# A change to a kernel

A Trainium2 kernel in Tile. Each change is traced through the code before it is run; then its result is given, and at the end why.

## The inputs

From the reference program:

~~~python
D_MODEL = 1024
BATCH = 1
SEQ = 1024
DEPTH = 1
DEC_BATCH = 8
DEC_SEQ = 4
PAST_LEN = 8192
PAGE_SIZE = 128
A_WIDTH = D_MODEL // 2
A_GROUPS = 4
A_GROUP_DIM = A_WIDTH // A_GROUPS
CHUNK = 128
B_HEADS = 8
HEAD_DIM = 64
B_WIDTH = B_HEADS * HEAD_DIM
KV_HEADS = 2
GQA = B_HEADS // KV_HEADS
BLOCK = 64
N_SELECT = 16
WINDOW = 512
CMP_HIDDEN = HEAD_DIM
N_KV_SLOTS = 6
N_PAGED_SLOTS = 4
QBLOCK = 128
D_FF = ((8 * D_MODEL // 3) + 127) // 128 * 128
CONV_W = 3
EPS = 1e-6
NEG = -1e30
FORCE_SCORE = 1e4
PAD_POS = -(2 ** 30)
KV_COLS = N_KV_SLOTS * KV_HEADS * HEAD_DIM
IN_COLS = 2 * A_WIDTH + B_WIDTH + KV_COLS + 3 * B_HEADS + 2 * D_MODEL
SPLIT_IDX = (2 * A_WIDTH, 2 * A_WIDTH + B_WIDTH, 2 * A_WIDTH + B_WIDTH + KV_COLS,
             2 * A_WIDTH + B_WIDTH + KV_COLS + 3 * B_HEADS)
kernel_name = "hybrid_gmlp_nsa_convffn_adaln_step"
~~~

The reference program's inputs, by name, type and shape:

~~~text
x_prompt: float32 [1, 1024, 1024]
x_sample: float32 [8, 4, 1024]
cache_kv: float32 [1, 640, 128, 4, 2, 64]
state_kv_win: float32 [1, 8, 512, 2, 2, 64]
state_ffn_conv: float32 [1, 8, 2, 5632]
page_table: int32 [8, 64]
c_prompt: float32 [1, 1024]
c_sample: float32 [8, 1024]
w_ada: float32 [1, 1024, 6144]
b_ada: float32 [1, 6144]
g_norm1: float32 [1, 1024]
w_in: float32 [1, 1024, 4376]
ln_v_g: float32 [1, 512]
ln_v_b: float32 [1, 512]
w_spatial: float32 [1, 4, 128, 128]
b_spatial: float32 [1, 4, 128]
cmp_pe: float32 [1, 2, 64, 64]
cmp_w1: float32 [1, 2, 64, 64, 64]
cmp_b1: float32 [1, 2, 64]
cmp_w2: float32 [1, 2, 64, 64]
cmp_b2: float32 [1, 2, 64]
w_branch_a: float32 [1, 512, 1024]
w_branch_b: float32 [1, 512, 1024]
w_out: float32 [1, 1024, 1024]
g_norm2: float32 [1, 1024]
w_up: float32 [1, 1024, 5632]
w_conv: float32 [1, 3, 5632]
b_conv: float32 [1, 5632]
w_down: float32 [1, 2816, 1024]
g_final: float32 [1024]
~~~

## The kernel

This version passes the check below. Parts that the changes do not touch are left out, as marked.

~~~python
from contextlib import ExitStack
import concourse.bass as bass
import concourse.tile as tile
from concourse import mybir
F32 = mybir.dt.float32
F32R = mybir.dt.float32r
BF = mybir.dt.bfloat16
I32 = mybir.dt.int32
AF = mybir.ActivationFunctionType
OP = mybir.AluOpType
AX = mybir.AxisListType
PSUM = bass.MemoryType.PSUM
R = 1056
NP = 1024
CH = ((0, 384), (384, 768), (768, 1056))
HR, HB = 528, 264
# ... lines 17 to 29 left out
class TP:
# ... lines 31 to 33 left out
    def __call__(self, shape, dt=F32, tag=None, bufs=None):
        TP.count += 1
        kw = {"name": f"t{TP.count}"}
        if tag is not None:
# ... lines 38 to 42 left out
def step_kernel(tc, A):
# ... lines 44 to 46 left out
    def mm(out, lhsT, rhs, start, stop, skip=False):
        m, n = lhsT.shape[-1], rhs.shape[-1] if len(rhs.shape) == 2 else rhs.shape[-1] * rhs.shape[-2]
        spent[0] += n * m * 4 / 128 if lhsT.dtype == F32 else n
        return pe.matmul(out, lhsT, rhs, start=start, stop=stop, skip_group_check=skip)
# ... lines 51 to 53 left out
    def behind(ins):
        queue = ExitStack()
        for i in ins:
            queue.enter_context(tc.issue_after(i.ins))
        return queue
    def new_pool(name, side=None):
        kw = {} if side is None else {"side": side}
# ... lines 61 to 77 left out
    S = new_pool("slots")
    NS = 24
    def slot(dt=F32):
        return S([128, R], dt, "S", NS)
# ... lines 82 to 113 left out
    def mask_steps(tmpi):
# ... lines 115 to 118 left out
        def part(shift, mask):
# ... lines 120 to 131 left out
        p_t, p_b4, p_g, p_h = part(2, 3), part(5, 3), part(0, 3), part(4, 1)
        p_raw, p_q = part(0, 127), part(2, 31)
# ... lines 134 to 169 left out
    W = new_pool("weights", "right")
    wq, RAWS = sync, 4
    R1 = new_pool("r1", "right")
    R0 = new_pool("r0")
    hblk = R1([32, 2, 64])
# ... lines 175 to 179 left out
    cT = R0([128, 8, 9])
    sync.dma_start(cT, A["cT"])
    X = R0([128, 8, R])
    xs = [X[:, k] for k in range(8)]
    def x_load(c):
        a, b = CH[c]
# ... lines 186 to 194 left out
    th = R0([128, 8, 9])
    act.activation(th, cT, AF.Tanh, scale=0.5)
    act.activation(R0([128, 1]), ones, AF.Sqrt)
# ... lines 198 to 200 left out
    WP = 524
    def ada_load(ch, raw, per, queue):
        tiles = []
        for p0 in range(0, 8, per):
            t = raw()
            queue.dma_start(t, A["w_ada"][ch][:, p0 * 512:(p0 + per) * 512])
            tiles.append(t)
        return tiles
    def ada_chunk(ch, tiles, per, own, bank, bank2):
        ps = bank()
# ... lines 211 to 221 left out
        dve.tensor_tensor(mod[:, ch * 4:ch * 4 + 4], v[:, :, 0:9],
                          bada[:, ch * 4:ch * 4 + 4, None].to_broadcast([128, 4, 9]), op=OP.add)
    def mod_scale(which, norm, f=0, n=8):
        m = C([128, n, 9])
        dve.tensor_scalar(m, mod[:, which * 8 + f:which * 8 + f + n], 1.0, None, op0=OP.add)
        dve.tensor_tensor(m, m, g123[:, norm, f:f + n, None].to_broadcast([128, n, 9]), op=OP.mult)
        return m
    def row_sums(pv, ts):
        w = ts[0].shape[1]
        for i in range(-(-w // 128)):
            n = min(128, w - 128 * i)
            for k, t in enumerate(ts):
                m = mm(pv[0:n, i:i + 1], t[:, 128 * i:128 * i + n], ones, k == 0, k == len(ts) - 1)
        return m
    def rstd_rows(acc, a, b, pv=None):
        w = b - a
        m1 = None
        if pv is None:
            pv = pT()
            m1 = row_sums(pv, [acc])
# ... lines 242 to 244 left out
        full = w // 128
        dve.tensor_scalar(v[:, 0:full], pv[:, 0:full], 1.0 / 1024, EPS, op0=OP.mult, op1=OP.add)
        if full < nt:
            n = w - 128 * full
            dve.tensor_scalar(v[0:n, full:nt], pv[0:n, full:nt], 1.0 / 1024, EPS, op0=OP.mult, op1=OP.add)
        y = newton_rsqrt(v, 4)
        ys.append(y)
        pr = pU()
        for i in range(nt):
            n = min(128, w - 128 * i)
            m2 = pe.transpose(pr[:, 128 * i:128 * i + n], y[0:n, i:i + 1].to_broadcast([n, 128]), ident[0:n, 0:n])
        return pr[:, 0:w], m1, m2
    roots, ys = [], []
# ... lines 258 to 260 left out
        act.activation(t, v, AF.Sqrt)
        dve.reciprocal(y, t)
        dve.tensor_tensor(t, y, v, op=OP.mult)
        dve.scalar_tensor_tensor(t, t, -0.5, y, op0=OP.mult, op1=OP.mult)
        roots.append(dve.scalar_tensor_tensor(y, t, 1.5, y, op0=OP.add, op1=OP.mult))
        return y
    def modulate(t, f, scale, shift, a, b, eng=dve):
        e = min(b, NP) - a
        act.activation(t[:, 0:e], t[:, 0:e], AF.Identity, scale=scale[:, f, 0:1], bias=shift[:, f, 0:1])
        if b > NP:
            ts = t[:, e:b - a].rearrange("p (b t) -> p b t", t=4)
            eng.tensor_tensor(ts, ts, scale[:, f, 1:9, None].to_broadcast([128, 8, 4]), op=OP.mult)
            eng.tensor_tensor(ts, ts, shift[:, f, 1:9, None].to_broadcast([128, 8, 4]), op=OP.add)
    def split(t, hi, lo):
# ... lines 275 to 289 stand in the diff
        act.copy(RB[:, a:b], rstd_rows(None, a, b, pv)[0])
    def x_mult(c):
# ... lines 292 to 299 stand in the diff
        split(raw, hi, lo)
# ... lines 301 to 316 stand in the diff
        return part
    def ada_turn(part):
        for _ in part:
            pass
    B1 = mod[:, 0:8]
    hh, hl = [], []
    for k in range(8):
        hh.append(slot(F32R))
        hl.append(slot(F32R))
    A1 = []
    scale_of = lambda k: A1[k // 4][:, k % 4, 0:1]
    shift_of = lambda k: B1[:, k, 0:1]
    def g_tile(k, a, b):
        t, hi = xs[k][:, a:b], hh[k][:, a:b]
        act.activation(hi, t, AF.Copy, scale=scale_of(k))
        return dve.scalar_tensor_tensor(hl[k][:, a:b], t, scale_of(k), hi.bitcast(F32), op0=OP.mult, op1=OP.subtract)
    def h_tile(k, a, b):
        e = min(b, NP)
        t, hi, lo = xs[k][:, a:b], hh[k][:, a:b], hl[k][:, a:b]
        tp = t[:, 0:e - a]
        if k % 3 == 2:
            pool.tensor_tensor(tp, tp, RB[:, a:e], op=OP.mult)
            act.activation(tp, tp, AF.Identity, scale=scale_of(k), bias=shift_of(k))
        else:
            dve.scalar_tensor_tensor(tp, tp, scale_of(k), RB[:, a:e], op0=OP.mult, op1=OP.mult)
            if e == b:
                act.activation(hi, t, AF.Identity, scale=1.0, bias=shift_of(k))
                return dve.scalar_tensor_tensor(lo, t, shift_of(k), hi.bitcast(F32), op0=OP.add, op1=OP.subtract)
            act.activation(tp, tp, AF.Identity, scale=1.0, bias=shift_of(k))
        act.copy(hi, t)
        return (pool if k % 3 == 2 else dve).tensor_tensor(lo, t, hi.bitcast(F32), op=OP.subtract)
    def sample_columns():
        v = X[:, :, NP:R]
        w = hs[:, 0:256].rearrange("p (k c) -> p k c", k=8)
        w4 = hs[:, 0:256].rearrange("p (k b t) -> p k b t", k=8, t=4)
        dve.tensor_tensor(w, v, RB[:, None, NP:R].to_broadcast([128, 8, 32]), op=OP.mult)
# ... lines 353 to 364 stand in the diff
            for tt in tts:
                x0 = tt * 128
                if k == 0:
                    banks[tt] = pA()[:, 0:262]
# ... lines 369 to 386 stand in the diff
        act.copy(out, ps[0:out.shape[0]])
        return out
    def key_out(tt):
        n, rk = min(128, R - tt * 128), kept[tt]
        dve.tensor_copy(G[0:n, tt, 12:18], rk[:, 256:262])
        pool.dma_start(A["o_rows"][0][tt * 128:tt * 128 + n], rk[:, 0:256])
    def turn_keys(tt):
        v = kept[tt][:, 0:256].rearrange("p (s h e d) -> p s h e d", s=2, h=2, e=2)
        for be in range(2):
            for dh in range(2):
# ... lines 397 to 454 stand in the diff
    with behind([last]):
        dve.tensor_scalar(ptab, ptab, 0, 639, op0=OP.max, op1=OP.min)
    for i in range(4):
        sync.dma_start(w1s[i][:, 0:1024], A["w1"][:, i * 8:(i + 1) * 8].rearrange("p d c -> p (d c)"))
    pec = R1([128, 32, 2])
    act.dma_start(pec, A["pe"])
    w2 = C2([128, 2, 64])
    dve.memset(w2, 0.0)
    for s in range(2):
        act.dma_start(w2[64 * s:64 * s + 64, s], A["w2"][64 * s:64 * s + 64])
    b1 = C2([128, 1])
    act.dma_start(b1, A["b1"])
    b2k = C2([128, 1])
    for h in range(2):
        act.dma_start(b2k[64 * h:64 * h + 64], A["b2"][0:64])
    b2v = C2([128, 2, 64])
    act.dma_start(b2v, bass.AP(tensor=A["b2"].tensor, offset=A["b2"].offset + 64, ap=[[0, 128], [0, 2], [1, 64]]))
    wq = act
    def weights_t(src, K):
        hi, lo = [], []
        for p0 in range(0, K, 4):
            n = min(4, K - p0)
            a, b = wload(src[:, p0 * 128:(p0 + n) * 128], n * 128)
            for i in range(n):
                hi.append(a[:, i * 128:(i + 1) * 128])
                lo.append(b[:, i * 128:(i + 1) * 128])
        return hi, lo
    def products(w, xh, xl, a, b, evac, behind=(), bank=pA):
        ps = bank()[:, 0:b - a]
        K = len(xh)
        for k in reversed(range(K)):
            with ExitStack() as queue:
                for step, ins in behind:
                    if K - 1 - k >= step:
                        queue.enter_context(tc.issue_after(ins.ins))
# ... lines 490 to 493 left out
    def dense(src, K, xh, xl, evac, load_weights=weights_t):
        w = load_weights(src, K)
        for a, b in CH:
# ... lines 497 to 502 left out
    def rows(ch, steps=[(tt, k) for tt in range(9) for k in range(8)]):
        hi, lo, full = [], [], [x[:, 262 * i:262 * i + 262] for x in raws[-4:] for i in range(2)]
        for a, b in wr:
            for i in range(2):
                hi.append(a[:, i * 262:(i + 1) * 262])
                lo.append(b[:, i * 262:(i + 1) * 262])
        banks = {}
        steps = [(8, k) for k in range(8)] + [s for s in steps if s[0] < 3] + [(8, 8)] + [s for s in steps if 3 <= s[0] < 8]
        for tt, k in steps:
# ... lines 512 to 514 left out
            if k == 0:
                banks[tt] = pA()[:, 0:262]
            ps = banks[tt]
            if tt == 8:
                if k < 8:
                    mm(ps[32 * (k % 4):32 * (k % 4) + 32], hs[:, 32 * k:32 * k + 32], full[k], k < 4, k >= 4)
                    if k == 7:
                        part = slot()[:, 0:262]
                        dve.tensor_copy(part, ps)
                    continue
                ps = pA()[:, 0:262]
                mm(ps, rep, part, True, True)
            else:
                mm(ps, hh[k][:, x0:x0 + 128], hi[k], k == 0, False)
                mm(ps, hh[k][:, x0:x0 + 128], lo[k], False, False)
                mm(ps, hl[k][:, x0:x0 + 128], hi[k], False, k == 7)
            if k < 7:
                continue
            ps = ps[c0 - x0:128]
            dve.tensor_copy(G[0:n, tt, 6 * ch:6 * ch + 6], ps[:, 256:262])
            if ch < 2:
                if ch == 0 and tt in VD:
                    dve.tensor_copy(vn[tt][:, ch * 256:(ch + 1) * 256], ps[:, 0:256])
                else:
                    act.copy(vn[tt][:, ch * 256:(ch + 1) * 256], ps[:, 0:256])
                if ch == 1:
                    act.activation(vn[tt], vn[tt], AF.Gelu_apprx_tanh)
                continue
            rk = R1([128, 262], F32, "rk", 9)[0:n, 0:256]
            act.copy(rk, ps[:, 0:256])
            pool.dma_start(A["o_rows"][1][c0:c0 + n], rk)
            if tt == 8:
                dve.tensor_copy(vs_new[0:32], rk)
            next(masks, None)
    KC, VC = slot(), slot()
    kc_of = lambda b: KC[:, b * 128:(b + 1) * 128]
    vc_of = lambda b: VC[:, b * 128:(b + 1) * 128]
    def w1(d, s):
        return w1s[d // 8][:, (d % 8) * 128 + 64 * s:(d % 8) * 128 + 64 * s + 64]
    b1t = C2([128, 1])
    pages, starts, freed = ([], [], []), [], {}
    def load_pages(items, after=None, share=(1, 4, 6), depth=2):
        for n in range(0, len(items), 4):
            i = items[n][2]
            own = 2 if share == "pool" and n == 12 else int(len(starts) % 8 in share) if share != "pool" else 0
            queue, kind = ((sync, mybir.EngineType.SP), (act, mybir.EngineType.Activation),
                           (pool, mybir.EngineType.Pool))[own]
            before = pages[own]
            def load():
                return nc.values_load_multi_w_load_instructions(
                    ptab[i // 64:i // 64 + 1, i % 64:i % 64 + 4], engines=[kind],
                    min_val=0, max_val=639, skip_runtime_bounds_check_because="the table was clamped on chip")[1]
            with ExitStack() as order:
                if len(before) >= depth:
                    order.enter_context(tc.issue_after(before[-depth].ins))
                if own and after is not None:
                    order.enter_context(tc.issue_after(after.ins))
                rs = load()
            for (dst, src, _), r in zip(items[n:n + 4], rs):
                d = queue.dma_start(dst, src[bass.ds(r, 1)].rearrange("g p c -> p (g c)"))
# ... lines 575 to 580 left out
    def compress_load(n):
        b, half = n // 2, n % 2
        home = "a"
        st = PG([128, 32, 256], F32, "st", 1)
        load_pages([(st[:, i], A["pcmp"], b * 64 + half * 32 + i) for i in range(32)], freed.get(home),
                   (1, 4, 6) if n < 4 else (1,))
        paged[n] = st, home
    def compress(n):
        if n not in paged:
            compress_load(n)
        st, home = paged.pop(n)
        ps = pU()
        for d in range(32):
            for s in range(2):
                m = mm(ps[64 * s:64 * s + 64, 0:128], w1(d, s),
# ... lines 596 to 598 left out
        return n, ps, home
    def compress_act(n, ps, home):
        g = small(128, "pa", 3).rearrange("p (h c) -> p h c", h=2)
        freed[home] = act.activation(g.rearrange("p h n -> p n h"), ps[:, 0:128].rearrange("p (n h) -> p n h", h=2),
                                     AF.Gelu_apprx_tanh, bias=b1t)
        hidden.append((n, g))
    def compress_end(m=None, bank=None):
        n, g = hidden.pop()
        b, half = n // 2, n % 2
        q0 = 64 * half
        pt = (bank or (pT if n >= 14 else pU))()
        with behind([m] if m else []):
            for h in range(2):
                mm(pt[64 * h:64 * h + 64, 0:64], w2[:, 0], g[:, h], True, True)
            for h in range(2):
                mm(pt[q0:q0 + 64, 64 + 64 * h:128 + 64 * h], g[:, h], w2[:, 1], True, True)
        with tc.high_priority() if n >= 14 else ExitStack():
            dve.tensor_scalar(kc_of(b)[:, 64 * half:64 * half + 64], pt[:, 0:64], b2k, None, op0=OP.add)
            dve.tensor_tensor(vc_of(b)[q0:q0 + 64], pt[q0:q0 + 64, 64:192],
                              b2v[q0:q0 + 64].rearrange("p h d -> p (h d)"), op=OP.add)
    xc = R1([128, 32, 2, 33])
    xb = xc[:, :, :, 0:32].rearrange("p d s (n h) -> p d s n h", h=2)
# ... lines 621 to 628 stand in the diff
    for _ in masks:
        pass
    ints.release()
    wr = rows_weights(0)
    first = compress(0)
    kcb = C2([128, 2, 16])
    dve.memset(kcb, 0.0)
    vcb = C2([128, 4, 128])
    dve.memset(vcb, 0.0)
    ps = pU()
    for d in range(32):
        for s in range(2):
            mm(ps[64 * s:64 * s + 64, 0:33], w1(d, s), xc[:, d, s], d == 0, d == 31)
    dve.tensor_tensor(b1t, ps[:, 32:33], b1, op=OP.add)
    gp = R1([128, 32])
    act.activation(gp.rearrange("p (h n) -> p n h", h=2), ps[:, 0:32].rearrange("p (n h) -> p n h", h=2),
                   AF.Gelu_apprx_tanh, bias=b1t)
# ... lines 646 to 653 left out
    vt = R1([32, 64])
    dve.tensor_tensor(vt, pt[0:32, 0:64], b2v[0:32, 0], op=OP.add)
    for j in range(4):
        dve.tensor_tensor(vcb[32 * j:32 * j + 32, j].rearrange("p (h d) -> p h d", h=2),
                          vt[:, None, :].to_broadcast([32, 2, 64]), hblk, op=OP.mult)
    compress_act(*first)
    compress_load(1)
    R1.release()
    RV = new_pool("rv", "right")
    RV2 = new_pool("rv2", "right")
    vn = [RV([128, 512]) for _ in range(8)] + [RV([32, 512])]
# ... lines 665 to 681 left out
    for g in range(4):
        dve.tensor_tensor(wsps[:, g], wsp4[:, g, None, :].to_broadcast([32, 8, 4]),
# ... lines 684 to 689 left out
    wr = rows_weights(1)
# ... lines 691 to 695 left out
    for tt in range(9):
# ... lines 697 to 703 left out
    for tt in range(9):
# ... lines 705 to 710 left out
    act.activation(G[:, 0:8], G[:, 0:8], AF.Tanh, scale=0.5)
    act.activation(G[0:32, 8], G[0:32, 8], AF.Tanh, scale=0.5)
# ... lines 713 to 717 left out
    for j in range(4):
        u = slot()
        dense(A["w_t"][j], 8, hh, hl,
              lambda a, b, ps, u=u: act.activation(u[:, a:b], ps, AF.Gelu_apprx_tanh))
        for s in range(3):
# ... lines 723 to 725 left out
            if s < 2:
                for i in range(4):
                    mm(ps[:, 128 * i:128 * i + 128], vn[4 * s + i][:, 128 * j:128 * j + 128], wsp[:, j], True, True)
                dve.tensor_tensor(tmp.rearrange("p (i t) -> p i t", t=128),
                                  ps.rearrange("p (i t) -> p i t", t=128),
                                  bsp[:, j, None, :].to_broadcast([128, 4, 128]), op=OP.add)
            else:
                mm(ps[:, 0:32], vn[8][:, 128 * j:128 * j + 128], wsps[:, j].rearrange("p b t -> p (b t)"), True, True)
                dve.tensor_tensor(tmp[:, 0:32].rearrange("p (b t) -> p b t", t=4),
                                  ps[:, 0:32].rearrange("p (b t) -> p b t", t=4),
                                  bsp[:, j, None, 0:4].to_broadcast([128, 8, 4]), op=OP.add)
# ... lines 737 to 752 left out
    def blocks(gr, bank):
# ... lines 754 to 756 left out
        dve.tensor_tensor(gt, pt[:, 0:24].rearrange("p (b h) -> p b h", h=8),
                          head01[:, None, :].to_broadcast([128, 3, 8]), op=OP.mult)
# ... lines 759 to 761 left out
        ps = bank()
# ... lines 763 to 769 left out
        act.activation(p, ps[:, 0:128], AF.Exp, bias=nm, accum_out=su)
# ... lines 771 to 813 left out
    quarter = lambda ts, k0, c: [tuple(t[:, c:c + HQ] for t in (hh[k], hl[k])) for k in range(k0, k0 + 4)]
    B11, B12, B21, B22 = quarter(hh, 0, 0), quarter(hh, 0, HQ), quarter(hh, 4, 0), quarter(hh, 4, HQ)
    T2, T3, T4 = ([(TR([128, HQ], F32R), TR([128, HQ], F32R)) for _ in range(4)] for _ in range(3))
    f32 = lambda x: (x[0].bitcast(F32), x[1].bitcast(F32))
    sum_tile = lambda i: TR([128, 512], F32, f"sum{i}", 1)
    def parts_into(x, hi, lo):
        act.copy(hi, x)
        dve.tensor_tensor(lo, x, hi.bitcast(F32), op=OP.subtract)
    def sums_of(k):
        (h11, l11), (h12, l12), (h21, l21), (h22, l22) = (f32(x[k]) for x in (B11, B12, B21, B22))
        t = slot()
# ... lines 825 to 836 left out
    def last_sums():
        t = slot()
# ... lines 839 to 845 left out
    def weight_parts(x):
        hi, lo = (W([128, WP], F32R, tag, 4)[:, 0:512] for tag in ("hi", "lo"))
        split(x, hi, lo)
        return [[t[:, c:c + 128] for c in range(0, 512, 128)] for t in (hi, lo)]
    def quarter_products(w, x, ps, first, last):
        for k in range(4):
            hi, lo = x[k]
            mm(ps, w[0][k], hi, first and k == 0, False, not (first and last))
            mm(ps, w[0][k], lo, False, False, not (first and last))
            mm(ps, w[1][k], hi, False, last and k == 3, not (first and last))
    rest = [tuple(t[:, 2 * HQ:R] for t in (hh[k], hl[k])) for k in range(8)]
    def raw_weights(items):
        raws = []
        for j, c in items:
            raws.append(W([128, WP], F32, "raw", RAWS)[:, 0:512])
            pool.dma_start(raws[-1], A["w_t"][j][:, c:c + 512])
        return raws
    def pair_load(m, n):
        return raw_weights(((m, 0), (n, 0), (n, 512), (m, 512)))
    def plain_output(raws, ev, between):
        out = slot()
        banks = [pA()[:, 0:b - a] for a, b in CH]
        for half in range(2):
            w = weight_parts(raws[half])
            for (a, b), ps in zip(CH, banks):
# ... lines 871 to 876 left out
    def pair(raws, ev, closing=False):
        a11, a21, a22, a12 = raws
        g, t = slot(), slot()
        first, second, third = slice(0, HQ), slice(HQ, 2 * HQ), slice(2 * HQ, R)
        plain = [pA()[:, 0:R - 2 * HQ] for _ in range(2)]
        X, S, Z = pA()[:, 0:HQ], pT()[:, 0:HQ], pT()[:, 0:HQ]
        add = lambda o, x, y: dve.tensor_tensor(o, x, y, op=OP.add)
# ... lines 884 to 941 left out
    def gate(o, x):
        act.activation(o, x, AF.Tanh, scale=0.5)
    def scaled(o, x):
        act.mul(o, x, 0.125)
    def copied(o, x):
        if o is not x:
            act.copy(o, x)
    def query(j, q):
        for h in range(2):
            dve.tensor_copy(QB[64 * h:64 * h + 64, :, h, :, j],
                            q[64 * h:64 * h + 64, NP:R].rearrange("p (b t) -> p b t", t=4))
# ... lines 953 to 957 left out
    def key(j, kr):
        kr_of.append(kr)
        dve.tensor_copy(k_new[:, j], kr[:, NP:R])
        pool.dma_start(A["o_k"][j], kr)
        if j == 1:
            for b in range(8):
                pool.dma_start(A["o_wsk"][b][:, 508:512], kr[:, NP + 4 * b:NP + 4 * b + 4])
# ... lines 965 to 969 left out
    PAIR = [(6, 7)] + [(10 + 2 * i, 11 + 2 * i) for i in range(8)] + [(9, 8)]
    raws = pair_load(*PAIR[0])
    for i in range(10):
        fn, ev, base = ((query, scaled, 4) if i < 1 else (merge_gate, gate, 10) if i < 9 else
                        (key, lambda o, x: act.copy(o, x), 8))
        work = pair(raws, ev, i == 9)
# ... lines 976 to 981 left out
        if i < 9:
            raws = pair_load(*PAIR[i + 1])
        out = next(work)
        for x, j in sorted(zip(out, PAIR[i]), key=lambda p: p[1]):
# ... lines 986 to 991 left out
    def key_tiles(j):
        k0, k1 = slot(F32R), slot(F32R)
        l0, l1 = slot(F32R), KX([128, NP], F32R) if j else slot(F32R)
        f = kr_of[j][:, 0:NP]
        for h, k, l in ((0, k0, l0), (1, k1, l1)):
            own, other = slice(64 * h, 64 * h + 64), slice(64 - 64 * h, 128 - 64 * h)
            act.copy(k[own, 0:NP], f[own])
            act.copy(k[other, 0:NP], f[own])
            dve.tensor_tensor(l[own, 0:NP], f[own], k[own, 0:NP].bitcast(F32), op=OP.subtract)
            dve.tensor_copy(l[other, 0:NP], l[own, 0:NP].bitcast(F32))
        KH.append((k0, k1))
        KL.append((l0, l1))
    def queries(i, l, qf=None):
        c0 = 128 * i
        qs = slot(F32R)
        if qf is None:
            dve.tensor_copy(qs[0:1, 0:1], l[0:1, 0:1].bitcast(F32))
        for j in range(4):
            q = qf[:, 128 * j:128 * j + 128] if qf is not None else qt[j][:, c0:c0 + 128]
# ... lines 1011 to 1016 left out
    qf = slot()[:, 0:512]
    fourteen = freed["a"]
    with behind([fourteen]):
# ... lines 1020 to 1026 left out
    W.release()
# ... lines 1028 to 1030 left out
    qt = [slot() for _ in range(4)]
    VV = [slot(), slot()]
    with behind([fourteen]):
# ... lines 1034 to 1042 left out
    def page_buffer():
        n = len(uses)
        uses.append(None)
        assert n < 4 or uses[n - 4] is not None
# ... lines 1047 to 1050 left out
    def near_scores(gr):
        use, st, _ = page_buffer()
# ... lines 1053 to 1058 left out
        ps = pM()
# ... lines 1060 to 1072 left out
        act.activation(s, s, AF.Exp, bias=nm, accum_out=su)
# ... lines 1074 to 1088 left out
    def near_values(gr):
        use, wv, pst = near.pop(gr)
# ... lines 1091 to 1103 left out
    def sel_scores(n):
# ... lines 1105 to 1109 left out
        use, st, after = page_buffer()
# ... lines 1111 to 1120 left out
        ps = pM()
        for c in reversed(range(4)):
            mm(ps[32 * c:32 * c + 32], qb, st[:, c, :, 0:128], True, True)
        dve.tensor_tensor(s[:, 0:512].rearrange("p (n i) -> p n i", i=64), ps.rearrange("p (n i) -> p n i", i=64),
                          MB[:, b, 8 * u:8 * u + 8, None].to_broadcast([128, 8, 64]), op=OP.add)
        dve.tensor_reduce(nm4[:, u:u + 1], s[:, 0:w], axis=AX.X, op=OP.max, negate=True)
        act.activation(s[:, 0:w], s[:, 0:w], AF.Exp, bias=nm4[:, u:u + 1], accum_out=s4[:, u:u + 1])
# ... lines 1128 to 1152 left out
    def sel_merge(b):
# ... lines 1154 to 1164 left out
        act.activation(f, nm4, AF.Exp, scale=-1.0, bias=nM)
# ... lines 1166 to 1184 left out
    def ada_late():
        ch = next(ada_next)
        use, st, _ = page_buffer()
        st = st.rearrange("p a b c -> p (a b c)")
        for p0 in (0, 2048):
            sync.dma_start(st[:, p0:p0 + 2048], A["w_ada"][ch][:, p0:p0 + 2048])
        part = ada_chunk(ch, [st], 8, lambda: R3([128, 544], F32, "su", 2)[:, 0:512], pM, pM)
        uses[use] = next(part)
        return part
# ... lines 1194 to 1197 left out
    def qtile(i):
# ... lines 1199 to 1201 left out
        ps = pM()
# ... lines 1203 to 1206 left out
        dve.tensor_tensor(s, ps[:, 0:128].rearrange("p (a n) -> p a n", n=16),
                          cmpadd[:, i, None, :].to_broadcast([128, 8, 16]), op=OP.add)
        m = R3([128, 8], F32, "cm", 4)
        dve.tensor_reduce(m, s, axis=AX.X, op=OP.max)
        dve.tensor_tensor(s, s, m[:, :, None].to_broadcast([128, 8, 16]), op=OP.subtract)
        act.activation(s, s, AF.Exp)
        dve.tensor_tensor(s, s, cmp01[:, i, None, :].to_broadcast([128, 8, 16]), op=OP.mult)
# ... lines 1214 to 1219 left out
        dve.tensor_tensor(s, s, z[:, :, None].to_broadcast([128, 8, 16]), op=OP.mult)
# ... lines 1221 to 1231 left out
    def scores(n, branch, heads):
# ... lines 1233 to 1236 left out
        ps = pD()
        L = 128 * nk
        w = L if len(heads) == 2 else L // 2
        for c in range(2):
            h = heads[c % len(heads)]
            hd = 4 * h + j
            k0 = 128 * first + (0 if len(heads) == 2 else c * w)
            last = len(heads) == 2 or c == 1
            edge = branch == 1 and i >= 4 and c == 0
            o = ps[:, c, 0:w]
            mm(o, qs[:, hd * 128:hd * 128 + 128], KH[branch][h][:, k0:k0 + w], True, False)
            mm(o, qs[:, hd * 128:hd * 128 + 128], KL[branch][h][:, k0:k0 + w], False, not (last or edge))
            if last:
# ... lines 1250 to 1252 left out
        P = slot()
        if len(heads) == 2:
            dve.tensor_reduce(m4[:, branch], ps[:, :, 0:w], axis=AX.X, op=OP.max, negate=True)
            for h in heads:
                act.activation(P[:, 512 * h:512 * h + w], ps[:, h, 0:w], AF.Exp,
                               bias=m4[:, branch, h:h + 1], accum_out=s4[:, branch, h:h + 1])
                probs[branch, h] = P[:, 512 * h:512 * h + w]
        else:
            h, = heads
            dve.tensor_reduce(m4[:, branch, h:h + 1], ps[:, :, 0:w], axis=AX.XY, op=OP.max, negate=True)
            act.activation(P[:, 0:L].rearrange("p (a c) -> p a c", a=2), ps[:, :, 0:w], AF.Exp,
                           bias=m4[:, branch, h:h + 1], accum_out=s4[:, branch, h:h + 1])
            probs[branch, h] = P[:, 0:L]
    def attend(n):
        if n >= len(units):
            return []
        i, _ = units[n]
        state[n] = R3([128, 2, 2], F32, "m4", 4), R3([128, 2, 2], F32, "s4a", 4), {}
        return [lambda b=b, hs=hs: scores(n, b, hs) for b in range(2) for hs in (((0,), (1,)) if i >= 4 else ((0, 1),))]
    def turn(n):
        if not 0 <= n < len(units):
            return []
        i, _ = units[n]
# ... lines 1276 to 1297 left out
        while rest:
            take = []
            while rest and sum(p[3] for p in take) + rest[0][3] <= 4:
                take.append(rest.pop(0))
            groups.append(take)
        return [lambda g=g: group(g) for g in groups]
    def norm(n):
# ... lines 1305 to 1309 left out
        pool.tensor_copy(f.rearrange("p (b h d) -> p b h d", b=2, h=2), s4[:, :, :, None].to_broadcast([128, 2, 2, 64]))
        state[n] += f,
    def values(n):
        i, j = units[n]
        _, _, probs, f = state.pop(n)
# ... lines 1315 to 1333 left out
    def advance(p):
        wait = next(p[1], None)
        if wait is None:
# ... lines 1337 to 1343 left out
    def deal():
        nonlocal m
        one_more()
        if begin is not None and m < 33 and spent[0] >= max(begin + m * every, turned_at[0] + US * 1.2 if m else 0):
# ... lines 1348 to 1351 left out
    held, turned, turned_at = {}, {}, [0]
    def sel_step(m):
        if m:
            while m - 1 not in turned:
                hurry()
            use, st, _ = held.pop(m - 1)
            sel_values(m - 1, use, st, turned.pop(m - 1))
# ... lines 1359 to 1369 left out
    every = UNIT * sum(i + 2 + min(i + 1, 5) for i, _ in units[2:]) // 32 + SEL
    begin, m = None, 0
    ya, ah, al = [], [], []
    def ya_load():
        for i in (0, 2):
            use, st, _ = page_buffer()
            st = st.rearrange("p a b c -> p (a b c)")[:, 0:2 * R].rearrange("p (j r) -> p j r", r=R)
            sync.dma_start(st, ya_d[i:i + 2].rearrange("j p r -> p j r"))
            ya.extend([st[:, 0], st[:, 1]])
            uses[use] = ()
        use, st, _ = page_buffer()
# ... lines 1381 to 1383 left out
    def ya_split(j):
        a, l = slot(F32R), slot(F32R)
        split(ya[j], a, l)
# ... lines 1387 to 1391 left out
    def step(n):
# ... lines 1393 to 1396 left out
        if ds:
            deal()
            ds.pop(0)()
        deal()
        if n >= 2:
            while tile_of[units[n - 2][0]][1] is None:
# ... lines 1403 to 1420 left out
        for r in range(rounds):
            for _ in range(2):
                deal()
                if gs:
                    gs.pop(0)()
            deal()
            if ds:
                ds.pop(0)()
# ... lines 1429 to 1435 left out
    with tc.manual_schedule(engines={mybir.EngineType.PE}):
# ... lines 1437 to 1448 left out
        def branch_a(m, bank):
            w = slot(F32R)
            split(wba[:, m], w[:, 0:512], w[:, 512:1024])
            w = [[w[:, c + 128 * k:c + 128 * k + 128] for k in range(4)] for c in (0, 512)]
            t = slot()
            dve.tensor_copy(t[0:1, 0:1], al[3].bitcast(F32)[0:1, R - 1:R])
            sync.dma_start(t, sig_d[m])
            for a, b in CH:
                products(w, ah, al, a, b,
                         lambda a, b, ps, t=t: dve.tensor_tensor(t[:, a:b], t[:, a:b], ps, op=OP.mult), bank=bank)
                for _ in range(3):
# ... lines 1460 to 1467 left out
    for gr in range(2):
        for j in range(4):
            for h in range(2):
                own = slice(64 * h, 64 * h + 64)
                dve.tensor_tensor(
                    qt[j][own, NP + 16 * gr:NP + 16 * gr + 16].rearrange("p (b t) -> p b t", t=4),
# ... lines 1474 to 1482 left out
    W = new_pool("weights3", "right")
    def raw_load(src, late=lambda t: t):
        t = late(W([128, 512], F32, "raw", 6))[:, 0:src.shape[1]]
        sync.dma_start(t, src)
        return t
    def weights(src, K, late=lambda t: t):
        w = [], []
        for k in range(0, K, 4):
            hi, lo = parts(raw_load(src[:, 128 * k:128 * min(k + 4, K)], late))
            w[0].extend(hi)
            w[1].extend(lo)
        return w
    def parts(x):
        n = x.shape[1]
        hi, lo = (W([128, 512], F32R, tag, 4)[:, 0:n] for tag in ("hi", "lo"))
        split(x, hi, lo)
        return [[t[:, c:c + 128] for c in range(0, n, 128)] for t in (hi, lo)]
    N2 = new_pool("n2")
    R4 = new_pool("r4")
    for j in range(4):
        a, l = slot(F32R), slot(F32R)
        split(qt[j], a, l)
        yh.append(a)
        yl.append(l)
    mh = [R4([128, R], F32R) for _ in range(8)]
    ml = [R4([128, R], F32R) for _ in range(8)]
    late = []
    for m in range(8):
# ... lines 1511 to 1513 left out
        def evac(a, b, ps, t=t, m=m):
            ins = dve.tensor_tensor(t[:, a:b], t[:, a:b], ps, op=OP.mult)
# ... lines 1516 to 1532 left out
    def squares(acc, x, a, b, eng=dve):
        if acc is None:
            acc = N2([128, 384], F32, "acc", 2)[:, 0:b - a]
            act.activation(acc, x, AF.Square)
            return acc
        sq = N2([128, 384], F32, "sq", 2)[:, 0:b - a]
        act.activation(sq, x, AF.Square)
        eng.tensor_tensor(acc, acc, sq, op=OP.add)
# ... lines 1541 to 1558 left out
    for a, b in CH:
        acc = None
        for m in range(8):
# ... lines 1562 to 1564 left out
            acc = squares(acc, x1[m][:, a:b], a, b)
# ... lines 1566 to 1577 left out
    RU = 1074
# ... lines 1579 to 1583 left out
    def half_products(w, x, banks, behind=(), start=True):
        steps = list(behind)
        for c in range(2):
            with ExitStack() as queue:
# ... lines 1588 to 1590 left out
                for k in range(4):
                    hi, lo = (x[k][:, HR * i + HB * c:HR * i + HB * c + HB] for i in range(2))
# ... lines 1593 to 1609 left out
    def conv(n, up):
# ... lines 1611 to 1613 left out
        acc = R5B([128, RU], F32, "acc", 2)
# ... lines 1615 to 1619 left out
    def first_products(j, behind=()):
        t = slot()
        X = [pA(), pA()]
# ... lines 1623 to 1644 left out
    def pair(j, cst, raws, sums, add_up, begun=None):
# ... lines 1646 to 1659 left out
        S, Z = [pT(), pT()], [pU(), pU()]
        if begun is None:
            X = [pA(), pA()]
# ... lines 1663 to 1677 left out
            end = parts(s4)
            half_products(end, B22, Z, (), False)
            add(ua, 1, Z, half_of(ua))
        else:
# ... lines 1682 to 1699 left out
            X = [pA(), pA()]
            product(a22, T4, X)
            add(ug, 0, X, u3)
            end = parts(s4)
# ... lines 1704 to 1755 left out
    for n, j in enumerate(PAIRS):
        end = pair(j, *(pair_weights(j) if j else loaded[0]), begun[j] if j < len(begun) else None)
# ... lines 1758 to 1766 left out
    def ff_pair(c):
        (a, b), k0 = CH[c], len(ff[c])
        w = b - a
        for k in (k0, k0 + 1):
            home = (0 if k < 6 else 1, 2 if k < 6 else 0 if k < 16 else 1, 0 if k < 6 else 1 if k < 16 else 2)[c]
            t = R6([128, 768], F32R, "ff", 16) if home == 1 else R6B([128, 768], F32R, "ff", 6) if home else slot(F32R)
            hi, lo = t[:, 0:w], t[:, 384:384 + w]
# ... lines 1774 to 1778 left out
    def down(m, f, ps, k0, k1, behind=()):
# ... lines 1780 to 1805 left out
    for n, (a, b) in enumerate(CH):
# ... lines 1807 to 1810 left out
        acc = None
        banks = {}
        for m in range(8):
# ... lines 1814 to 1834 left out
            for i in range(3) if n == 0 and m == 2 else (m,):
                residual(x1[i], i, gate2, a, b, banks.pop(i), x1[i])
                if n == 2 and i == 7:
                    sq = N2([128, 384], F32, "sq", 2)[:, 0:b - a]
                    act.activation(sq, x1[i][:, a:b], AF.Square)
                else:
                    acc = squares(acc, x1[i][:, a:b], a, b)
# ... lines 1842 to 1850 left out
        else:
            pv = pT()
# ... lines 1853 to 1867 left out
def layouts(np, i):
# ... lines 1869 to 1879 left out
    def stat(a):
        K, M = a.shape
# ... lines 1882 to 1943 left out
~~~

## The check

Each version is built for the chip and then run in the instruction-level simulator with its race detector on. The run must end, and the outputs must be finite and agree with the reference within bounds. A version can fail by a data race, a semaphore race, a deadlock, NaN or inf, wrong values, a read of memory that it has not written, or a refusal by the build. The simulator fills memory that was never written with NaN and refuses most reads of bytes that still belong to an earlier tile. Tile gives a tile its slot at its first write; tiles of one tag take their slots in the order in which the code first writes them, while other ready work may be reordered; a deadlock over slots is found when the kernel is built.

## Change 1, to the kernel above

~~~diff
--- before.py
+++ after.py
@@ -275,15 +275,21 @@
         act.copy(hi, t)
         dve.tensor_tensor(lo, t, hi.bitcast(F32), op=OP.subtract)
     RB = R0([128, R])
-    def x_sums(c):
+    def x_squares(c, k0, k1, acc=None):
         a, b = CH[c]
-        sq = [R0([128, 384], F32, "sq", 4)[:, 0:b - a] for k in range(8)]
-        for k in range(8):
-            act.activation(sq[k], xs[k][:, a:b], AF.Square)
-            if k:
-                dve.tensor_tensor(sq[0], sq[0], sq[k], op=OP.add)
+        for k in range(k0, k1):
+            s = R0([128, 384], F32, "sq", 3)[:, 0:b - a] if c < 2 or k < 2 else s
+            if c == 2:
+                pool.tensor_tensor(s, xs[k][:, a:b], xs[k][:, a:b], op=OP.mult)
+            else:
+                act.activation(s, xs[k][:, a:b], AF.Square)
+            if acc is not None:
+                (pool if c == 2 else dve).tensor_tensor(acc, acc, s, op=OP.add)
+            acc = s if acc is None else acc
+        return acc
+    def x_rows(acc):
         pv = pT()
-        row_sums(pv, sq[0:1])
+        row_sums(pv, [acc])
         return pv
     def x_root(c, pv):
         a, b = CH[c]
@@ -292,8 +298,8 @@
         a, b = CH[c]
         for k in range(8):
             (pool if k % 3 == 2 else dve).tensor_tensor(xs[k][:, a:b], xs[k][:, a:b], RB[:, a:b], op=OP.mult)
-    def wload(src, n, home=None):
-        raw = home() if home else W([128, WP], F32, "raw", RAWS)[:, 0:n]
+    def wload(src, n):
+        raw = W([128, WP], F32, "raw", RAWS)[:, 0:n]
         wq.dma_start(raw, src)
         hi = W([128, WP], F32R, "hi", 4)[:, 0:n]
         lo = W([128, WP], F32R, "lo", 4)[:, 0:n]
@@ -301,16 +307,27 @@
         raws.append(raw)
         return hi, lo
     raws = []
-    def rows_weights(ch, home=None):
-        return [wload(A["w_rows"][ch][:, p0 * 262:(p0 + 2) * 262], 524, home) for p0 in range(0, 8, 2)]
+    def rows_load(ch, home=None):
+        out = []
+        for p0 in range(0, 8, 2):
+            out.append(home() if home else W([128, WP], F32, "raw", RAWS)[:, 0:524])
+            wq.dma_start(out[-1], A["w_rows"][ch][:, p0 * 262:(p0 + 2) * 262])
+        return out
+    def rows_split(raw):
+        hi, lo = W([128, WP], F32R, "hi", 4)[:, 0:524], W([128, WP], F32R, "lo", 4)[:, 0:524]
+        split(raw, hi, lo)
+        return hi, lo
+    def rows_weights(ch):
+        return [wload(A["w_rows"][ch][:, p0 * 262:(p0 + 2) * 262], 524) for p0 in range(0, 8, 2)]
     half = lambda: slot()[:, 0:1024]
     early = {2: ada_load(2, half, 2, sync)}
-    wr = rows_weights(2)
+    raw2 = rows_load(2)
     early[3] = ada_load(3, half, 2, sync)
     x_load(1)
     x_load(2)
     early[0] = ada_load(0, half, 2, sync)
     early[1] = ada_load(1, half, 2, sync)
+    raw3 = rows_load(3, lambda: slot()[:, 0:524])
     def ada_products(ch):
         part = ada_chunk(ch, early[ch], 2, lambda: R0([128, 512], F32, "me", 1), pA, pT)
         next(part)
@@ -353,12 +370,12 @@
         for f in range(2):
             dve.tensor_tensor(w4[:, 4 * f:4 * f + 4], w4[:, 4 * f:4 * f + 4],
                               A1[f][:, :, 1:9, None].to_broadcast([128, 4, 8, 4]), op=OP.mult)
-        dve.tensor_tensor(w4, w4, B1[:, :, 1:9, None].to_broadcast([128, 8, 8, 4]), op=OP.add)
+        end = dve.tensor_tensor(w4, w4, B1[:, :, 1:9, None].to_broadcast([128, 8, 8, 4]), op=OP.add)
         act.copy(v, w)
+        return end
     G = C2([128, 9, 24])
-    hi2, lo2 = ([w[:, i * 262:(i + 1) * 262] for pair in wr for w in pair[p:p + 1] for i in range(2)] for p in range(2))
-    raw2 = [x[:, 262 * i:262 * i + 262] for x in raws[-4:] for i in range(2)]
-    banks, kept = {}, []
+    banks, kept, hi2, lo2 = {}, [], [], []
+    full = [x[:, 262 * i:262 * i + 262] for x in raw2 for i in range(2)]
     def key_rows(c, k0, k1):
         tts = range(3 * c, min(3 * c + 3, 8))
         for k in range(k0, k1):
@@ -369,18 +386,18 @@
                 mm(banks[tt], hh[k][:, x0:x0 + 128], hi2[k], k == 0, False)
                 mm(banks[tt], hh[k][:, x0:x0 + 128], lo2[k], False, False)
                 mm(banks[tt], hl[k][:, x0:x0 + 128], hi2[k], False, k == 7)
-        if k1 == 8:
-            for tt in tts:
-                rk = R1([128, 262], F32, "rk", 9)
-                act.activation(rk, banks.pop(tt), AF.Copy, scale=ys[c][:, tt - 3 * c:tt - 3 * c + 1])
-                kept.append(rk)
+    def key_scaled(c):
+        for tt in range(3 * c, min(3 * c + 3, 8)):
+            rk = R1([128, 262], F32, "rk", 9)
+            act.activation(rk, banks.pop(tt), AF.Copy, scale=ys[c][:, tt - 3 * c:tt - 3 * c + 1])
+            kept.append(rk)
     def grouped(x):
         ps = pA()[:, 0:262]
         for k in range(8):
-            mm(ps[32 * (k % 4):32 * (k % 4) + 32], x(k), raw2[k], k < 4, k >= 4)
+            mm(ps[32 * (k % 4):32 * (k % 4) + 32], x(k), full[k], k < 4, k >= 4)
         return ps
     def added(ps, out):
-        part = R0([128, 384], F32, "sq", 4)[:, 0:262]
+        part = R0([128, 384], F32, "sq", 3)[:, 0:262]
         dve.tensor_copy(part, ps)
         ps = pA()[:, 0:262]
         mm(ps, rep, part, True, True)
@@ -397,58 +414,84 @@
                 (dve if dh else pool).tensor_copy(
                     xb[64 * dh:64 * dh + 64, :, :, 2 * tt + be, :].rearrange("p d s h -> p s h d"),
                     v[64 * be:64 * be + 64, :, :, dh, :])
-    spare = lambda: slot()[:, 0:524]
-    with tc.manual_schedule(engines={mybir.EngineType.PE}):
+    ET = mybir.EngineType
+    with tc.manual_schedule(engines={ET.PE, ET.DVE, ET.Activation, ET.Pool}):
+        acc = x_squares(0, 0, 8)
         part = ada_products(2)
-        sums = [x_sums(0)]
         ada_turn(part)
         A1.append(mod_scale(1, 0, 0, 4))
+        sums = x_rows(acc)
         for k in range(4):
+            for out, w in zip((hi2, lo2), rows_split(raw2[k])):
+                out.extend(w[:, 262 * n:262 * n + 262] for n in range(2))
             g_tile(k, *CH[0])
         key_rows(0, 0, 4)
-        x_root(0, sums[0])
+        x_root(0, sums)
         part = ada_products(3)
         ada_turn(part)
         A1.append(mod_scale(1, 0, 4, 4))
         for k in range(4, 8):
             g_tile(k, *CH[0])
         key_rows(0, 4, 8)
-        for k in range(8):
-            last = g_tile(k, *CH[1])
+        acc2 = x_squares(2, 0, 8)
+        for k in range(4):
+            g_tile(k, *CH[1])
+        acc = x_squares(1, 0, 4)
+        key_scaled(0)
         key_rows(1, 0, 4)
-        sums.append(x_sums(1))
+        for k in range(4, 8):
+            g_tile(k, *CH[1])
+        x_squares(1, 4, 8, acc)
         key_rows(1, 4, 6)
-        x_root(1, sums[1])
+        sums = x_rows(acc)
+        for k in range(4):
+            g_tile(k, 768, NP)
         key_rows(1, 6, 8)
-        for k in range(8):
+        x_root(1, sums)
+        for k in range(4, 8):
             g_tile(k, 768, NP)
+        key_scaled(1)
         part = ada_products(0)
-        sums.append(x_sums(2))
-        key_rows(2, 0, 4)
+        key_rows(2, 0, 2)
         ada_turn(part)
-        x_root(2, sums[2])
+        h_tile(0, *CH[0])
+        h_tile(1, *CH[0])
+        key_rows(2, 2, 4)
+        sums = x_rows(acc2)
+        wr = [rows_split(raw3[0])]
+        h_tile(2, *CH[0])
+        h_tile(3, *CH[0])
         part = ada_products(1)
-        key_rows(2, 4, 8)
+        x_root(2, sums)
+        key_rows(2, 4, 6)
+        wr.append(rows_split(raw3[1]))
         ada_turn(part)
         hs = slot()
-        wr = rows_weights(3, spare)
         sample_columns()
-        b0 = R0([128, 384], F32, "sq", 4)[:, 0:256].rearrange("p (k m) -> p k m", k=8)
+        b0 = R0([128, 384], F32, "sq", 3)[:, 0:256].rearrange("p (k m) -> p k m", k=8)
         dve.tensor_copy(b0, B1[:, :, 0:1].to_broadcast([128, 8, 32]))
+        key_rows(2, 6, 8)
+        key_scaled(2)
+        wr.append(rows_split(raw3[2]))
+        h_tile(4, *CH[0])
+        wr.append(rows_split(raw3[3]))
         bias = grouped(lambda k: b0[:, k])
         sample = grouped(lambda k: hs[:, 32 * k:32 * k + 32])
+        h_tile(5, *CH[0])
+        bias = added(bias, R0([128, 384], F32, "sq", 3)[:, 0:262])
+        kept.append(added(sample, R1([128, 262], F32, "rk", 9)[0:32]))
+        for k in (6, 7):
+            last = h_tile(k, *CH[0])
+        raws.extend(raw3)
+    for c in (1, 2):
         for k in range(8):
-            last = h_tile(k, *CH[0])
-        bias = added(bias, R0([128, 384], F32, "sq", 4)[:, 0:262])
-        kept.append(added(sample, R1([128, 262], F32, "rk", 9)[0:32]))
-    for c in (1, 2):
-        with behind([last]):
-            for k in range(8):
+            with behind([last]):
                 last = h_tile(k, *CH[c])
     for tt in range(9):
-        if tt < 8:
-            dve.tensor_tensor(kept[tt], kept[tt], bias, op=OP.add)
-        key_out(tt)
+        with behind([last]):
+            if tt < 8:
+                dve.tensor_tensor(kept[tt], kept[tt], bias, op=OP.add)
+            key_out(tt)
     w1s = [slot() for _ in range(4)]
     ptab = C2([8, 64], I32)
     act.dma_start(ptab, A["pt"])
@@ -621,8 +664,9 @@
     pool.tensor_copy(xc[:, :, :, 32], pec)
     R0.release()
     PG = new_pool("pages")
-    for tt in range(8):
-        turn_keys(tt)
+    with behind([last]):
+        for tt in range(8):
+            turn_keys(tt)
     ints = new_pool("ints")
     masks = mask_steps(ints)
     rows(3)
~~~

### Trace

1. The diff in order.
 - `x_sums` becomes `x_squares` plus `x_rows`. Tag "sq" in R0 goes from 4 to 3 buffers, and chunk 2 moves to Pool.
 - `wload` loses `home`. `rows_load` and `rows_split` are new, on tags "raw", "hi", "lo".
 - `raw2 = rows_load(2)` replaces the early split. `raw3 = rows_load(3, lambda: slot()[:, 0:524])` is issued before the block and takes four tiles of tag "S".
 - `sample_columns` returns `end`.
 - `hi2`, `lo2` start empty, and `full` is built from `raw2`.
 - `key_rows` loses its scaling, which becomes `key_scaled`.
 - `added` uses "sq" with 3 buffers.
 - The block is scheduled by hand for PE, DVE, Activation and Pool instead of PE alone, with a new order.
 - Later `h_tile`, key and `turn_keys` work is put behind `last`.

2. `x_squares`, tag "sq", 3 buffers. Chunk 0: k=0 takes one buffer and becomes `acc`. k=1 and k=2 take the others. k=3 waits for the add of k=1, which DVE runs before anything that depends on k=3. Chunk 2: k=0 gives `acc2`, k=1 gives `s`, and k=2..7 reuse that same `s` in order on Pool. Both inputs are SBUF, so Pool may run it. Chunk 1 then holds its `acc` beside `acc2`, and the third buffer turns over once each add ends. `s` of chunk 2 is freed by Pool work already written earlier. No cycle here.

3. "sq" at the end of the block. After `x_rows(acc2)` the accumulator is free. `b0`, `part` and the output `bias` are three tiles, and `b0` is dead after the first `grouped`. The second `part` finds the first freed. This fits in 3.

4. Tags "hi" and "lo", 4 buffers each. `rows_split(raw2[k])` for k=0..3 fills four pairs before `key_rows(0, 0, 4)`. Does `rows_split(raw3[0])` wait for something later? Pair 0 serves k=0 and k=1, and its last matmuls are in `key_rows(2, 0, 2)`, written earlier. `raw3[1]` needs the end of k=2,3 (`key_rows(2, 2, 4)`), `raw3[2]` needs k=4,5 (`key_rows(2, 4, 6)`), and `raw3[3]` needs k=6,7 (`key_rows(2, 6, 8)`). Each is written before the split, so these close.

5. Names and data. `hi2` receives two entries per `raw2[k]`, eight in all before the first read at k=0. `ys[0]` exists after `x_root(0, ...)`, and `key_scaled(0)` comes later. `h_tile(0..3, *CH[0])` reads `B1[:, k]` for k<4, which `ada_turn` of chunk 0 wrote. `h_tile(4, ...)` follows the turn of chunk 1. The overwrite of `hh[k][:, 0:384]` follows `key_rows(0, 4, 8)`. `raws.extend(raw3)` makes `raws[-4:]` in `rows(3)` the four raw3 tiles, because the `rows_weights(0)` call comes after `rows(3)`. The values look right.

6. Tag "S". `NS = 24` and every `slot()` takes one of 24. `ada_load(ch, half, 2, sync)` runs `range(0, 8, 2)`, so it takes four tiles. The first writes in code order are:
 - early[2]: 4 tiles, total 4.
 - early[3]: 4, total 8.
 - early[0]: 4, total 12.
 - early[1]: 4, total 16.
 - raw3: 4, total 20.
 - then `hh[k]`, `hl[k]` as `g_tile` first writes them, 16 tiles.

 The first 20 are DMA writes on `sync` (`wq, RAWS = sync, 4`). None of them needs a result of the block, and they precede the `hh` writes in the code.

7. Old count for comparison. The old raw3 tiles came from `rows_weights(3, spare)` after `ada_turn` of chunk 1. At the last first write of `hl[7]` the live tiles were early[0] 4, early[1] 4 and hh/hl 16, exactly 24. It fitted with none spare.

8. The new count is run by hand.
 - `ada_products(2)` and `ada_turn` end early[2]: 20 - 4 = 16 live.
 - `g_tile(0..3, *CH[0])` adds hh[0..3] and hl[0..3], 8 tiles: 24 live, full.
 - `key_rows(0, 0, 4)` and `x_root(0, sums)` take no printed slot.
 - `ada_products(3)` and `ada_turn` end early[3]: 20 live.
 - `g_tile(4, ...)` takes two: 22. `g_tile(5, ...)` takes two: 24.
 - `g_tile(6, ...)` has `act.activation(hi, t, AF.Copy, ...)` as the first write of `hh[6]`, and no slot is free.

9. Can any of the 24 be released without passing `g_tile(6)`?
 - hh/hl[0..5] are read by `key_rows(1, ...)`, by `key_rows(2, ...)` and finally by `rows(3)`, all later.
 - early[0] is read by `ada_products(0)`, which stands after `key_rows(0, 4, 8)`, both chunk-1 key groups and the remaining `g_tile` calls.
 - early[1] is read by `ada_products(1)`, later still.
 - raw3 is read by `rows_split(raw3[0])` after `key_rows(2, 2, 4)`, and by `full` in `rows(3)`.

 Could the scheduler move `ada_products(0)` forward? PE, DVE, Activation and Pool are all under `manual_schedule`, so they keep code order. On PE, `key_rows(0, 4, 8)` precedes it and its k=6 matmul reads `hh[6]`. On Activation the blocked write itself stands in front. So the slot waits for early[0], early[0] waits for PE, and PE waits for `hh[6]`.

10. Could raw3 be first written after `hh` and escape the count? Tiles of one tag are first written in code order, and the raw3 DMAs stand before every `g_tile`. Even if all four landed late, they would still sit ahead of `hh[0]` in the order. The left-out lines of `ada_chunk` could only hold early tiles longer, since early[0] is not passed to it until `ada_products(0)`. The shortage is four slots, 28 wanted against 24.

11. The remaining places, briefly. In the tail, `with behind([last])` only adds edges to an earlier `h_tile` instruction on its own engine, pointing backward, so these edges alone form no cycle. `key_scaled` empties chunk banks before `key_rows(2, 0, 2)` claims more. The bank counts of pA lie in left-out lines.

12. Weighing. Everything except tag "S" closed. The slot shortage needs no timing luck: the early raw3 loads hold four slots that the old order left to hh/hl[6..7]. The build is expected to find a cycle over slots at the first write of `hh[6]`, before anything runs in the simulator.

Verdict before the run: it deadlocks (chance of passing: 4 in 100).

### Result

The version deadlocked.

~~~text
DeadlockException: Deadlock detected!
Tile t229_1294 (needed by I-1295, InstDMACopy from kernel.py::303) is waiting for a slot of tag 'raw' of pool 'weights' (bufs=4); all of that tag's slots are held by t30_165, t31_167, t32_169, t33_171.
Tile t62_221 (needed by I-377, InstActivation from kernel.py::348) is waiting for a slot of tag 'S' of pool 'slots' (bufs=24); all of that tag's slots are held by t38_185, t39_187, t40_189, t41_191, t42_193, t43_195, t44_197, t45_199, t46_201, t47_203, t48_205, t49_207, t50_209, t51_210, t52_211, t53_212, t54_213, t55_214, t56_215, t57_216, t58_217, t59_218, t60_219, t61_220.
If the tiles on a line above must be live at the same time, raise bufs= for their tag or give some of them another tag.
  line 1973, in kernel: with tile.TileContext(nc, schedule_with_timeline_sim=True) as tc:
~~~

## Why change 1 failed

Another version passed the same check. Against the failing version (the hunks that bear on the fault; 5 others are left out):

~~~diff
--- before.py
+++ after.py
@@ -307,11 +310,11 @@
         raws.append(raw)
         return hi, lo
     raws = []
-    def rows_load(ch, home=None):
+    def rows_load(ch, home=None, queue=sync):
         out = []
         for p0 in range(0, 8, 2):
             out.append(home() if home else W([128, WP], F32, "raw", RAWS)[:, 0:524])
-            wq.dma_start(out[-1], A["w_rows"][ch][:, p0 * 262:(p0 + 2) * 262])
+            queue.dma_start(out[-1], A["w_rows"][ch][:, p0 * 262:(p0 + 2) * 262])
         return out
     def rows_split(raw):
         hi, lo = W([128, WP], F32R, "hi", 4)[:, 0:524], W([128, WP], F32R, "lo", 4)[:, 0:524]
@@ -327,7 +330,6 @@
     x_load(2)
     early[0] = ada_load(0, half, 2, sync)
     early[1] = ada_load(1, half, 2, sync)
-    raw3 = rows_load(3, lambda: slot()[:, 0:524])
     def ada_products(ch):
         part = ada_chunk(ch, early[ch], 2, lambda: R0([128, 512], F32, "me", 1), pA, pT)
         next(part)
@@ -452,6 +454,7 @@
             g_tile(k, 768, NP)
         key_scaled(1)
         part = ada_products(0)
+        raw3 = rows_load(3, lambda: slot()[:, 0:524], act)
         key_rows(2, 0, 2)
         ada_turn(part)
         h_tile(0, *CH[0])
~~~

The message lists 24 holders of tag 'S'. Counting tiles in code order names them: t38 to t41 are `early[0]`, t42 to t45 `early[1]`, t46 to t49 `raw3`, and t50 to t61 `hh[0..5]` and `hl[0..5]`. That is 4+4+4+12 = 24. The waiting t62 is `hh[6]`, first written by `act.activation(hi, t, AF.Copy, scale=scale_of(k))`.

The cause is `raw3 = rows_load(3, lambda: slot()[:, 0:524])` before the block. The remaining tiles still need `early[0]` 4, `early[1]` 4, `raw3` 4 and hh/hl 16, which is 28 against `NS = 24`. The first release would be `early[0]`, by `ada_products(0)`. PE, in code order, reaches it only after `key_rows(0, 4, 8)`, which reads `hh[6]`.

The deciding rules are the code's fixed order under `manual_schedule` and the checker's rule that tiles of a tag are first written in code order. The 'raw' line is likely a consequence: t30 to t33 are `raw2`, whose last reader `grouped` lies beyond the stall.

The repair deletes the early call and issues it after `part = ada_products(0)`, on the `act` queue through the new `queue` argument. `raw3` can then take the slots of `early[0]`: 4+4+16 = 24. That cures the shortage; no printed hunk changes `NS`.

On a chip. The build stops while the instructions are being ordered, so no program exists and nothing reaches a chip.

The trace in hindsight. The forecast was right. Steps 8 to 10 decided it. They give 24 live tiles at `hh[6]`, no release reachable, and 28 wanted against 24, and the message's holder list matches tile by tile. Step 7's old total, 4+4+16 = 24, also recounts correctly.

Step 12 is false in "Everything except tag "S" closed": step 11 had left the pA bank counts to left-out lines, so that place stayed open. Tag 'raw', which the message also names, got no step of its own. Step 9 has two slips that do not touch the verdict: chunk 1 has three key groups (`key_rows(1, 0, 4)`, `key_rows(1, 4, 6)` and `key_rows(1, 6, 8)`), not "both", and `rows(3)` is not the final reader of hh/hl, since `dense(A["w_t"][j], 8, hh, hl, ...)` reads them later.

Step 9 leaned on the left-out body of `ada_chunk` for when `early[0]` and `early[1]` are released, and no printed reader comes sooner. The printed hunks of the passing version add only the `raw3` loads to the hand schedule, do not touch the `behind([last])` edges, and keep `rows_split`; five hunks are left out, so its pass supports the doubts closed on those only as far as they too leave them alone.

To carry over. When a load is moved ahead of a hand-scheduled block, add its tiles to those of the same tag already live, and recount at each later first write, asking whether the next release lies behind that write in the fixed engine order.
